# A change to a kernel

A Trainium2 kernel in raw Bass. Each change is traced through the code before it is run; then its result is given, and at the end why.

## The inputs

From the reference program:

~~~python
D_MODEL = 1024
BATCH = 1
SEQ = 2048
DEPTH = 1
DEC_BATCH = 1
DEC_SEQ = 32
PAST_LEN = 1024
CHUNK = 64
MIX_WIDTH = D_MODEL
SB_WIDTH = MIX_WIDTH // 2
SB_HEAD_DIM = 64
SB_HEADS = SB_WIDTH // SB_HEAD_DIM
POOL_WIDTH = MIX_WIDTH - SB_WIDTH
POOL_WINDOWS = (2, 4, 8, 16)
POOL_GROUPS = len(POOL_WINDOWS)
POOL_GC = POOL_WIDTH // POOL_GROUPS
POOL_HIST = max(POOL_WINDOWS) - 1
IN_WIDTH = 3 * SB_WIDTH + POOL_WIDTH
D_FF = -(-8 * D_MODEL // (3 * 256)) * 256
Q_BLOCK = 128
ALPHA = (2 * DEPTH) ** 0.25
BETA = (8 * DEPTH) ** -0.25
LN_EPS = 1e-5
kernel_name = "stickbreak_pool_hybrid_stream_step"
_drawn_inputs = setup_inputs
def setup_inputs(seed: int = 0) -> dict:
    key = jax.random.key(seed)
    ks = jax.random.split(key, 16)
    f32 = jnp.float32
    nrm = lambda k_, s: jax.random.normal(k_, s, f32)
    col_scale = jnp.concatenate([jnp.ones((2 * SB_WIDTH,), f32), jnp.full((SB_WIDTH,), BETA, f32),
                                 jnp.ones((POOL_WIDTH,), f32)])
    return {
        "x_prompt": nrm(ks[0], (BATCH, SEQ, D_MODEL)),
        "x_sample": nrm(ks[1], (DEC_BATCH, DEC_SEQ, D_MODEL)),
        "cache_k": nrm(ks[2], (DEC_BATCH, PAST_LEN, SB_HEADS, SB_HEAD_DIM)),
        "cache_v": nrm(ks[3], (DEC_BATCH, PAST_LEN, SB_HEADS, SB_HEAD_DIM)) * BETA,
        "state_pool": nrm(ks[4], (DEC_BATCH, POOL_HIST, POOL_WIDTH)),
        "w_in": nrm(ks[5], (D_MODEL, IN_WIDTH)) * (D_MODEL ** -0.5) * col_scale[None, :],
        "pool_w": nrm(ks[6], (POOL_GROUPS, POOL_GC, POOL_GC)) * (POOL_GC ** -0.5),
        "pool_scale": 1.0 + 0.02 * nrm(ks[7], (POOL_WIDTH,)),
        "w_out": nrm(ks[8], (MIX_WIDTH, D_MODEL)) * (MIX_WIDTH ** -0.5) * BETA,
        "ln1_g": 1.0 + 0.02 * nrm(ks[9], (D_MODEL,)),
        "ln1_b": 0.02 * nrm(ks[10], (D_MODEL,)),
        "w_gate": nrm(ks[11], (D_MODEL, D_FF)) * (D_MODEL ** -0.5),
        "w_up": nrm(ks[12], (D_MODEL, D_FF)) * (D_MODEL ** -0.5) * BETA,
        "w_down": nrm(ks[13], (D_FF, D_MODEL)) * (D_FF ** -0.5) * BETA,
        "ln2_g": 1.0 + 0.02 * nrm(ks[14], (D_MODEL,)),
        "ln2_b": 0.02 * nrm(ks[15], (D_MODEL,)),
    }
def setup_inputs(seed=0):
    import zlib
    import numpy as np
    out = dict(_drawn_inputs(seed))
    spreads = {}
    factors = {'cache_k': 20.968,
     'pool_scale': 22.05,
     'ln1_g': 2.813,
     'ln1_b': 2.873,
     'ln2_g': 8.238,
     'ln2_b': 8.231,
     'cache_v': 4.312}
    for name, (base, spread) in spreads.items():
        noise = np.random.default_rng([zlib.crc32(name.encode()), seed]).standard_normal(out[name].shape)
        drawn = base * np.exp(spread * noise) if base else spread * noise
        out[name] = __import__('jax').numpy.asarray(drawn.astype(out[name].dtype))
    for name, factor in factors.items():
        out[name] = (out[name] * factor).astype(out[name].dtype)
    return out
~~~

## The kernel

This version passes the check below. Parts that the changes do not touch are left out, as marked.

~~~python
import itertools
from collections import namedtuple
from contextlib import ExitStack, contextmanager
import concourse.bass as bass
from concourse import mybir
F32 = mybir.dt.float32
F32R = mybir.dt.float32r
ALU = mybir.AluOpType
ACT = mybir.ActivationFunctionType
P = 128
D = 1024
KD = D // P
SEQ = 2048
DEC = 32
TOK = SEQ + DEC
# ... lines 16 to 20 left out
HD = 64
HC = SBW // P
WINDOWS = (2, 4, 8, 16)
HIST = 15
# ... lines 25 to 29 left out
BLOCKS = 4
BT = 4
BW = BT * P
# ... lines 33 to 49 left out
ITEMS = list_items()
N = len(ITEMS)
BASE = [next(n for n in range(N) if ITEMS[n].block == b) for b in range(BLOCKS)] + [N]
def r32(ap):
    return ap.bitcast(F32)
def build(nc, x_prompt, x_sample, cache_k, cache_v, state_pool, w_in, pool_w, pool_scale, w_out,
# ... lines 56 to 61 left out
    sp = state_pool.rearrange("a t c -> (a t) c")
# ... lines 63 to 68 left out
    pp_out = pool_prompt.rearrange("a t c -> (a t) c")
# ... lines 70 to 73 left out
    mixT_d = nc.dram_tensor("mixT_scratch", [2, D, TOK], F32R).ap()
# ... lines 75 to 79 left out
    def sem(n):
        used.append(nc.alloc_semaphore(name=n))
        return used[-1]
# ... lines 83 to 94 left out
    def sb(ctx, n, shape, dt=F32):
        return ctx.enter_context(nc.sbuf_tensor(n, shape, dt))
    with top:
        passed = nc.alloc_semaphore(name="passed")
        bank = [top.enter_context(nc.psum_tensor(f"bank{i}", [P, 512], F32)) for i in range(8)]
# ... lines 100 to 133 left out
def stream(nc, ctx, sem, sb, passed, bank, ident, ident_r, mask_r, maskd_r, eps_t, qT_d, kT_d, kcT_d, vp_d, vs_d, vc_d,
           mixT_d, xp, xs, ck, cv, state, w_in, pool_w, pool_scale, w_out, ln1_g, ln1_b, w_gate, w_up, w_down,
           ln2_g, ln2_b, yp, ys, kp_out, vp_out, ks_out, vs_out, pp_out, ps_out):
    XW = BW + DEC
# ... lines 138 to 148 left out
    gain, bias = sb(ctx, "gain", [P, D]), sb(ctx, "bias", [P, D])
# ... lines 150 to 153 left out
        lo = sb(ctx, n, [P, *dims], F32R)
# ... lines 155 to 160 left out
    gw3_from = nc.sbuf_base - 8 * KD * P
# ... lines 162 to 192 left out
        hi, lo = piece(f"wo_hi{u}", (KD, QW)), piece(f"wo_lo{u}", (KD, QW))
# ... lines 194 to 205 left out
    SEEN = HIST + 1
    S0 = SEEN + BW + SEEN
# ... lines 208 to 210 left out
    def staging(b, main, d_room, nat_room):
        w, wide = (XW, S0 + DEC) if b == 0 else (BW, SEEN + BW)
        n = "first" if b == 0 else "later"
        return (main.tile(f"{n}_colu", (wide,), F32), [main.tile(f"{n}_lad{k}", (wide,), F32) for k in range(2)],
                [[main.tile(f"{n}_qk{u}{j}", (w,)) for j in range(2)] for u in range(2)],
                main.tile(f"{n}_col", (w,), F32), main.tile(f"{n}_vparts", (BT, 2, 2, HD)),
# ... lines 217 to 223 stand in the diff
    colu, lad, qk, col, vparts, d_parts, nat = ([x, y, y, y] for x, y in zip(
        staging(0, first_room, first_room, first_room), staging(1, weights_room, acc_s_room, slot3_room)))
    nat_s = first_room.tile("nat_s", (P,), F32, DEC)
    vparts_s = first_room.tile("vparts_s", (2, 2, HD), F32R, DEC)
    tails_first = first_room.tile("tails_first", (P,), F32, DEC)
    hist_in, pw_raw = first_room.tile("hist_in", (SBW,), F32, DEC), first_room.tile("pw_raw", (4, P), F32)
    hist, rcount = first_room.tile("hist", (4, SEEN), F32), first_room.tile("rcount", (SEEN,), F32)
    pw = [weights_room.tile(f"pw{j}", (4, P)) for j in range(2)]
# ... lines 232 to 238 stand in the diff
        return (n // 16, *CHUNKS[n % 16])
    def done_slot(n):
        m = n % 16
        return PS * (n // 16) + (6 + 2 * m if m < 2 else 62 + 2 * (m - 14) if m >= 14 else 4 * m + 4)
    done_at = {done_slot(n): n for n in range(NP)}
# ... lines 244 to 259 left out
    def evictions(b, n):
        if b == 0:
            return [(p_bank(0, n, slice(at0, at0 + w)), slice(at0, at0 + w)) for at0, w in parts_of(0, 2)]
        return [(p_bank(b, n, slice(0, BW)), slice(0, BW))]
# ... lines 264 to 268 left out
    def pair_of(n):
        b, kind, c = place(n)
        return 0 if kind == POOLED else 1 if kind == KEY else 1 - c % 2
    use_of, stored_before = {}, [[0], [0]]
    for n in range(NP):
        if place(n)[1] != VALUE:
            u = pair_of(n)
            use_of[n] = len(stored_before[u]) - 1
            stored_before[u].append(stored_before[u][-1] + (64 if n < 16 else 32))
    nat_use = {n: i for i, n in enumerate(n for n in range(NP) if place(n)[1] in (KEY, VALUE))}
# ... lines 279 to 284 stand in the diff
        return 4 * b + c
    def nat_stored_before(i):
# ... lines 287 to 289 left out
    XP = 4 * BLOCKS + 1
    def px_bank(b, t):
        return D_BANK if b or t % 2 == 0 else T_BANK
    def x_before(b):
        return 4 * b + (b > 0)
    w_loaded = [sem(f"w_loaded{u}") for u in range(3)]
# ... lines 296 to 304 stand in the diff
    pre_loaded, pre_done = [sem(f"pre_loaded{k}") for k in range(3)], sem("pre_done")
    parts_stored = [sem(f"parts_stored{u}") for u in range(2)]
    nat_stored, v_stored, tails_stored = sem("nat_stored"), sem("v_stored"), sem("tails_stored")
    kc_loaded, kc_turned, kc_hi, kc_lo, kc_stored = (sem(f"kc_{n}") for n in ("loaded", "turned", "hi", "lo", "stored"))
    vc_loaded, vc_hi, vc_lo, vc_stored = (sem(f"vc_{n}") for n in ("loaded", "hi", "lo", "stored"))
    k_loaded, v_loaded = ([sem(f"{n}_loaded{u}") for u in range(r)] for n, r in (("k", RK), ("v", RV)))
    q_loaded = [sem(f"q_loaded{u}") for u in range(2)]
    q_zeroed, z_parts, av_parts = sem("q_zeroed"), sem("z_parts"), sem("av_parts")
    z_done, beta_done, rest_done, left_done, carry_done, a_done, turn_done, aT_hi, aT_lo, av_done = (
        sem(f"a_{n}") for n in ("z", "beta", "rest", "left", "carry", "a", "turn", "aT_hi", "aT_lo", "av"))
    o_moved, o_sum, o_hi_done, o_lo_done, o_stored = (
        sem(f"o_{n}") for n in ("moved", "sum", "hi", "lo", "stored"))
    mixT_loaded, x_loaded, par_loaded = sem("mixT_loaded"), sem("x_loaded"), sem("par_loaded")
    wo_loaded = [sem(f"wo_loaded{u}") for u in range(2)]
    wo_hi, wo_lo, m_sums, m_added = (sem(n) for n in ("wo_hi", "wo_lo", "m_sums", "m_added"))
    bn, var, lnd, rs, centred, normed, shifted = (
        sem(f"n_{n}") for n in ("bn", "var", "ln", "rs", "centred", "normed", "shifted"))
    x_turned, x_hi, x_lo = (sem(f"x_{n}") for n in ("turned", "hi", "lo"))
    g_loaded = [sem(f"g_loaded{u}") for u in range(4)]
    d_loaded = [sem(f"d_loaded{u}") for u in range(2)]
    g_hi, g_lo, u_lo, d_hi, d_lo = (sem(n) for n in ("g_hi", "g_lo", "u_lo", "d_hi", "d_lo"))
    gate_up, sig, silu, prod, h_hi, h_lo, down, summed = (
        sem(f"f_{n}") for n in ("gate_up", "sig", "silu", "prod", "h_hi", "h_lo", "down", "sum"))
    y_stored, filled = sem("y_stored"), sem("filled")
    GU_BANK, D_BANK, Z_BANK, T_BANK, O_BANK = 0, 2, 4, 6, 7
# ... lines 330 to 382 left out
        return next(g for g, (lo, hi) in enumerate(SEGMENTS) if lo <= n < hi)
# ... lines 384 to 400 left out
    LN = [(1, 0), (1, 1), (2, 0), (1, 2), (2, 1), (1, 3), (2, 2), (2, 3)]
    ln_tiles = [sum(tiles_of(b) for _, b in LN[:i]) for i in range(len(LN) + 1)]
    def ln_index(which, b):
        return LN.index((which, b))
    SLOTS = 264
    FP = PS * BLOCKS
    ATTENTION, MIX = range(2)
# ... lines 408 to 420 stand in the diff
    def chunks(b):
        return [(0, BW)] if b < BLOCKS - 1 else [(0, XW // 2), (XW // 2, XW // 2)]
    def gu_bank(g, n):
        return bank[(GU_BANK if n == 0 else Z_BANK) + g]
    d_before = [2 * PAIRS * sum(tiles_of(a) for a in range(b)) for b in range(BLOCKS + 1)]
    def downs_done(b, p):
        return d_before[b] + 2 * tiles_of(b) * (p + 1)
    with nc.Block() as block:
        @block.sync
        def _(sp):
# ... lines 431 to 484 left out
            def store_o(g):
                it = ITEMS[group_last[g]]
                sp.wait_ge(o_lo_done, g + 1)
                for j, part in enumerate((o_hi, o_lo)):
                    if it.sample:
                        dst = mixT_d[j, it.head * HD:(it.head + 4) * HD, SEQ:TOK].rearrange("(h d) t -> d h t", h=4)
                        src = part[:, 0:4 * DEC].rearrange("d (h t) -> d h t", h=4)
                    else:
                        dst = mixT_d[j, it.head * HD:(it.head + 1) * HD, it.block * BW:(it.block + 1) * BW]
# ... lines 494 to 596 left out
            def store_y(b, t):
                sp.wait_ge(shifted, ln_tiles[ln_index(2, b)] + t + 1)
                dst = ys if t == BT else yp[b * BW + t * P:b * BW + (t + 1) * P, :]
# ... lines 600 to 627 left out
            def store_pooled(n):
                sp.wait_ge(pooled_lo, order_of(n, POOLED) + 1)
                store_pair(n, mixT_d, SBW + place(n)[2] * P)
            def store_natural(n):
                b, kind, c = place(n)
                dst, dst_s = (kp_out, ks_out) if kind == KEY else (vp_out, vs_out)
                sp.wait_ge(nat_done, nat_use[n] + 1)
                sp.dma_start(dst.rearrange("(t p) c -> p t c", p=P)[:, BT * b:BT * b + BT, c * P:(c + 1) * P], nat[b][:])\
                  .then_inc(nat_stored, 16)
                if b == 0:
                    sp.dma_start(dst_s[:, c * P:(c + 1) * P], nat_s[:]).then_inc(nat_stored, 16)
            def store_values(n):
                b, kind, c = place(n)
                sp.wait_ge(p_vlo, order_of(n, VALUE) + 1)
                for h in range(2):
                    sp.dma_start(r32(vp_d[2 * c + h, BT * b:BT * b + BT, :, :].rearrange("t p x -> p t x")),
                                 r32(vparts[b][:, :, h, :, :].rearrange("p t j d -> p t (j d)"))).then_inc(v_stored, 16)
                if b == 0:
                    sp.dma_start(r32(vs_d[2 * c:2 * c + 2, :, :].rearrange("h r x -> r h x")),
                                 r32(vparts_s[:].rearrange("p h j d -> p h (j d)"))).then_inc(v_stored, 16)
            def store_tails(b, c):
                sp.wait_ge(tails_done, c + 1 + 4 * (b > 0))
# ... lines 650 to 656 stand in the diff
                sp.dma_start(kin[:], ck[t * P:(t + 1) * P, :]).then_inc(kc_loaded, 16)
            def store_cached_keys(t):
                sp.wait_ge(kc_lo, t + 1)
                for j in range(2):
                    sp.dma_start(r32(kcT_d[j].rearrange("(c p) t -> p c t", p=P)[:, :, t * P:(t + 1) * P]),
                                 r32(kparts[:, j, :, :])).then_inc(kc_stored, 16)
            def load_cached_values(t):
                sp.wait_ge(kc_turned, t + 1)
                sp.dma_start(vin[:], cv[t * P:(t + 1) * P, :]).then_inc(vc_loaded, 16)
            def store_cached_values(t):
                sp.wait_ge(vc_lo, t + 1)
                sp.dma_start(r32(vc_d[:, t, :, :].rearrange("h p x -> p h x")),
                             r32(vparts_c[:].rearrange("p h j d -> p h (j d)"))).then_inc(vc_stored, 16)
# ... lines 670 to 685 stand in the diff
            load_px(0, 2)
# ... lines 687 to 691 left out
            sp.dma_start(hist_in[1:1 + HIST, :], state).then_inc(pre_loaded[0], 16)
# ... lines 693 to 696 left out
            for b in range(BLOCKS):
                for s in range(PS):
# ... lines 699 to 706 left out
                        load_gate(1)
# ... lines 708 to 720 stand in the diff
            load_gate(2)
# ... lines 722 to 761 left out
        def _(pe):
# ... lines 763 to 802 left out
            def values(u):
                it, cols = ITEMS[u], columns(u)
# ... lines 805 to 842 left out
            def mixing(b, m):
# ... lines 844 to 847 left out
                turned, weights = mixT, wo
# ... lines 849 to 865 left out
            def turn_x(b, t):
                pe.wait_ge(shifted, ln_tiles[ln_index(1, b)] + t + 1)
                if b:
                    pe.wait_ge(prod, 2 * PAIRS * b)
# ... lines 870 to 878 stand in the diff
                done = x_before(b) + t
# ... lines 880 to 882 left out
                if done > (b == 0):
                    pe.wait_ge(x_lo, done - (b == 0))
                if t == 0 and b:
                    pe.wait_ge(nat_done, 8 * b)
                    pe.wait_ge(pooled_lo, 4 * b)
# ... lines 888 to 891 left out
            def product(b, s):
# ... lines 893 to 896 left out
                if part == 0 and ks.start == 0:
# ... lines 898 to 901 left out
                    if n >= 2:
                        pe.wait_ge(p_evicted[n % 2], n // 2)
                if m < 2 and ks.start == 0 and len(parts) == 2:
                    pe.wait_ge(x_lo, x_before(b) + (2 if part == 0 else BT + (b == 0)))
# ... lines 906 to 911 left out
                    y.then_inc(p_done, 1)
# ... lines 913 to 919 stand in the diff
                    m = pe.transpose(bank[D_BANK][:, t * P:(t + 1) * P], col[b][:, t * P:(t + 1) * P], ident[:, :])
# ... lines 921 to 928 stand in the diff
                        pe.wait_ge(tails_done, c)
                    pe.transpose(bank[O_BANK][0:DEC, 0:P], colu[0][:, S0:S0 + DEC], ident[:, :]).then_inc(tails_turned, 1)
# ... lines 931 to 936 stand in the diff
                b, kind, c = place(n)
                i = order_of(n, POOLED)
# ... lines 939 to 946 stand in the diff
                if b == 0:
                    outs.append((bank[O_BANK][:, P:P + DEC], slice(BW + SEEN, BW + SEEN + DEC)))
                for out, cols in outs:
                    for x, (weight, j) in enumerate(((0, 0), (0, 1), (1, 0))):
                        m = pe.matmul(out, pw[weight][:, c, :], d_parts[b][j][:, cols], start=x == 0, stop=x == 2)
# ... lines 952 to 958 stand in the diff
            def turn_history():
# ... lines 960 to 964 left out
            def gate(b, p, e, g, i):
                pair = PAIRS * b + p
                L = 4 * pair + 2 * e + g
                if i == 0:
# ... lines 969 to 973 left out
                    if p == 0 and e == 0 and g == 0:
                        pe.wait_ge(x_lo, XP + BT * b + tiles_of(b))
                    if pair + e == 0:
                        pe.wait_ge(p_evicted[g], NP // 2)
# ... lines 978 to 986 left out
            def downs(b, p, d):
                pair = PAIRS * b + p
                t, half = divmod(d, 2)
                index = downs_done(b, p - 1) + d
# ... lines 991 to 1004 left out
            for b in range(BLOCKS):
                for s in range(PS):
# ... lines 1007 to 1018 left out
                    product(b, s)
# ... lines 1020 to 1032 stand in the diff
            for b in range(BLOCKS):
                for p in range(PAIRS):
# ... lines 1035 to 1054 left out
        def _(act):
            def attention(g, s):
                lo, hi = SEGMENTS[g]
                u = lo + s - AT_HI
                if lo <= u < hi:
                    cols = columns(u)
# ... lines 1061 to 1128 left out
            def hidden_hi(b, p, e):
# ... lines 1130 to 1132 left out
                act.activation(hT[e][0][:, 0:w], hT[e][2][:, 0:w], ACT.Copy).then_inc(h_hi, 1)
            def turned_hi(done, at, t):
                act.wait_ge(x_turned, done + 1)
                cols = cols_of(t) if t < BT else slice(BW, XW)
                for q in range(2):
                    src = bank[at + q][:, :].rearrange("p (k n) -> p k n", k=4)
                    m = act.activation(x1T[0][:, 4 * q:4 * q + 4, cols], src[:, :, rows_of(t)], ACT.Copy)
                m.then_inc(x_hi, 1)
            def weights_hi(n):
# ... lines 1142 to 1154 stand in the diff
                if stored_before[u][use_of[n]]:
# ... lines 1156 to 1174 stand in the diff
                        act.wait_ge(d_made, i)
                    if b in (0, BLOCKS - 1) and c:
                        act.wait_ge(tails_turned, c + 4 * (b > 0))
# ... lines 1178 to 1186 stand in the diff
                if order_of(n, VALUE):
                    act.wait_ge(v_stored, v_stored_before(order_of(n, VALUE)))
                src = bank[D_BANK][:, :].rearrange("p (t h d) -> p t h d", t=BT, h=2)
                m = act.activation(vparts[b][:, :, :, 0, :], src, ACT.Copy)
                if b == 0:
                    m = act.activation(vparts_s[:, :, 0, :],
                                       bank[T_BANK][0:DEC, 0:P].rearrange("p (h d) -> p h d", h=2), ACT.Copy)
                m.then_inc(p_vhi, 1)
            def differences_hi(n):
                b, kind, c = place(n)
                i = order_of(n, POOLED)
                act.wait_ge(d_made, i + 1)
                if i:
                    act.wait_ge(pooled, i)
                act.activation(d_parts[b][0][:], lad[b][(c + 1) % 2][:, 0:S0 + DEC - SEEN if b == 0 else BW], ACT.Copy)\
                   .then_inc(d_hi_done, 1)
# ... lines 1203 to 1207 left out
            def pool_hi(n):
# ... lines 1209 to 1218 left out
            def cached_keys_hi(t):
                act.wait_ge(kc_turned, t + 1)
                if t:
                    act.wait_ge(vc_stored, 16 * t)
                act.activation(kparts[:, 0, :, :].rearrange("p c n -> p (c n)"), bank[D_BANK + 1][:], ACT.Copy)\
                   .then_inc(kc_hi, 1)
# ... lines 1225 to 1228 left out
            for b in range(BLOCKS):
                for s in range(PS):
# ... lines 1231 to 1236 left out
                    if s == 1 and b == 0:
                        for t in (2, 3, BT):
                            turned_hi(t, px_bank(0, t), t)
                        weights_hi(2)
                    if s in (PS - 4, PS - 2):
                        turned_hi(x_before(b + 1) + (s - PS + 4) // 2, D_BANK, (s - PS + 4) // 2)
                    if S in done_at:
# ... lines 1244 to 1263 stand in the diff
                    more = pair + 1 < PAIRS * BLOCKS
                    for i in range(4):
# ... lines 1266 to 1315 left out
        def _(dve):
            def attention(g, s):
# ... lines 1318 to 1329 left out
                if lo <= u < hi:
                    cols = columns(u)
# ... lines 1332 to 1416 left out
            def add_down(b, p, d):
                t, half = divmod(d, 2)
                index = downs_done(b, p - 1) + d
                dve.wait_ge(down, index + 1)
# ... lines 1421 to 1423 left out
                else:
                    dve.wait_ge(summed, index - 2 * tiles_of(b) + 1)
                    m = dve.tensor_tensor(x, bank[D_BANK + index % 2][:], x, ALU.add)
                m.then_inc(summed, 1)
            def weights_lo(n):
                dve.wait_ge(w_hi, n + 1)
# ... lines 1430 to 1447 stand in the diff
                src = bank[D_BANK][:, :].rearrange("p (t h d) -> p t h d", t=BT, h=2)
                m = dve.tensor_tensor(vparts[b][:, :, :, 1, :], src, r32(vparts[b][:, :, :, 0, :]), ALU.subtract)
                if b == 0:
                    m = dve.tensor_tensor(vparts_s[:, :, 1, :], bank[T_BANK][0:DEC, 0:P].rearrange("p (h d) -> p h d", h=2),
                                          r32(vparts_s[:, :, 0, :]), ALU.subtract)
                m.then_inc(p_vlo, 1)
            def natural(n):
                b, i = n // 16, nat_use[n]
                dve.wait_ge(nat_turned, i + 1)
                if i:
                    dve.wait_ge(nat_stored, nat_stored_before(i))
                m = dve.tensor_copy(nat[b][:].rearrange("p t c -> p (t c)"), bank[D_BANK][:])
                if b == 0:
                    m = dve.tensor_copy(nat_s[:], bank[T_BANK][0:DEC, 0:P])
                m.then_inc(nat_done, 1)
            links = itertools.count(1)
# ... lines 1464 to 1495 stand in the diff
                dve.wait_ge(d_hi_done, order_of(n, POOLED) + 1)
                dve.tensor_tensor(d_parts[b][1][:], lad[b][(c + 1) % 2][:, 0:w], r32(d_parts[b][0][:]), ALU.subtract)\
                   .then_inc(d_lo_done, 1)
            def tails(b, c):
# ... lines 1500 to 1509 stand in the diff
                dve.wait_ge(pooled_hi, order_of(n, POOLED) + 1)
                outs = [(bank[D_BANK + 1][:, :], slice(0, BW))]
# ... lines 1512 to 1516 left out
                m.then_inc(pooled_lo, 1)
            def cached_keys_lo(t):
                dve.wait_ge(kc_hi, t + 1)
                dve.tensor_tensor(kparts[:, 1, :, :].rearrange("p c n -> p (c n)"), bank[D_BANK + 1][:],
                                  r32(kparts[:, 0, :, :].rearrange("p c n -> p (c n)")), ALU.subtract).then_inc(kc_lo, 1)
            def turned_lo(done, at, t):
                dve.wait_ge(x_hi, done + 1)
                cols = cols_of(t) if t < BT else slice(BW, XW)
                for q in range(2):
                    src = bank[at + q][:, :].rearrange("p (k n) -> p k n", k=4)
                    to = (slice(None), slice(4 * q, 4 * q + 4), cols)
                    m = dve.tensor_tensor(x1T[1][to], src[:, :, rows_of(t)], r32(x1T[0][to]), ALU.subtract)
                m.then_inc(x_lo, 1)
# ... lines 1530 to 1540 left out
            for b in range(BLOCKS):
                for s in range(PS):
# ... lines 1543 to 1552 left out
                    if S == 6:
# ... lines 1554 to 1560 left out
                        dve.tensor_copy(hist[:], bank[O_BANK][:, 0:4 * DEC].rearrange("p (g n) -> p g n", g=4)[:, :, 0:SEEN])\
                           .then_inc(hist_done, 1)
                        dve.wait_ge(hist_done, 1)
                    if s in (PS - 4, PS - 2):
# ... lines 1565 to 1591 stand in the diff
                    more = pair + 1 < PAIRS * BLOCKS
# ... lines 1593 to 1648 left out
        def _(pool):
# ... lines 1650 to 1695 left out
            def up_lo(L):
                pool.wait_ge(g_hi, L + 1)
                pool.tensor_tensor(gw[L % 4][1][:], gw[L % 4][2][:], r32(gw[L % 4][0][:]), ALU.subtract).then_inc(u_lo, 1)
            def down_lo(pair, e):
                pool.wait_ge(d_hi, 2 * pair + e + 1)
                pool.tensor_tensor(dw[e][1][:], dw[e][2][:], r32(dw[e][0][:]), ALU.subtract).then_inc(d_lo, 1)
# ... lines 1702 to 1704 left out
            def weights_lo(n):
                pool.wait_ge(w_hi, n + 1)
                hi, lo, raw = gw[(n + 2) % 3]
                pool.tensor_tensor(lo[:], raw[:], r32(hi[:]), ALU.subtract).then_inc(w_lo, 1)
            def cached_values(t):
                src = vin[:, :].rearrange("p (h d) -> p h d", h=HEADS)
                pool.wait_ge(vc_loaded, 16 * (t + 1))
                pool.wait_ge(kc_stored, 32 * (t + 1))
                pool.tensor_copy(vparts_c[:, :, 0, :], src).then_inc(vc_hi, 1)
                pool.wait_ge(vc_hi, t + 1)
                pool.tensor_tensor(vparts_c[:, :, 1, :], src, r32(vparts_c[:, :, 0, :]), ALU.subtract).then_inc(vc_lo, 1)
            pool.memset(hist_in[:], 0.0).then_inc(pre_done, 1)
            slot = itertools.count()
            for b in range(BLOCKS):
                for s in range(PS):
                    S = PS * b + s
# ... lines 1721 to 1728 stand in the diff
                    for i in range(4):
# ... lines 1730 to 1775 left out
~~~

## The check

Each version is built for the chip and then run in the instruction-level simulator with its race detector on. The run must end, and the outputs must be finite and agree with the reference within bounds. A version can fail by a data race, a semaphore race, a deadlock, NaN or inf, wrong values, a read of memory that it has not written, or a refusal by the build. The simulator fills memory that was never written with NaN and refuses most reads of bytes that still belong to an earlier tile.

## Change 1, to the kernel above

~~~diff
--- before.py
+++ after.py
@@ -217,7 +217,6 @@
                 [d_room.tile(f"{n}_d{j}", (wide - SEEN,)) for j in range(2)],
                 nat_room.tile(f"{n}_nat", (BT, P), F32))
     kin = slot3_room.tile("kin", (SBW,), F32)
-    tails_later = nc.alloc_sbuf_tensor_at("tails_later", [P, P], F32, offset=gw3_from)
     vin = nc.alloc_sbuf_tensor_at("vin", [P, SBW], F32, offset=gw3_from)
     kparts = slot3_room.tile("kparts", (2, HC, P))
     vparts_c = nc.alloc_sbuf_tensor_at("vparts_c", [P, HEADS, 2, HD], F32R, offset=gw3_from + 4 * SBW)
@@ -232,7 +231,7 @@
     pscale, halo = weights_room.tile("pscale", (4,), F32), weights_room.tile("halo", (4, SEEN), F32)
     KEY, POOLED, VALUE, QUERY = "kuvq"
     W_COLUMN = {QUERY: 0, KEY: 4, VALUE: 8, POOLED: 12}
-    CHUNKS = [(kind, c) for c in range(4) for kind in (KEY, POOLED, VALUE)] + [(QUERY, c) for c in range(4)]
+    CHUNKS = [(kind, c) for c in range(4) for kind in (POOLED, KEY, VALUE)] + [(QUERY, c) for c in range(4)]
     PS = 64
     NP = BLOCKS * len(CHUNKS)
     def place(n):
@@ -279,6 +278,11 @@
     pair_order = {n: i for i, n in enumerate(n for n in range(NP) if place(n)[1] in (KEY, QUERY))}
     def order_pair(n):
         return pair_order[n]
+    def used_before(uses, n):
+        return sum(x < n for x in uses)
+    KC_AT = [(b, s) for b in (1, 2, 3) for s in (20, 32, 44)][1:]
+    def cached_before(b, s):
+        return sum(x < (b, s) for x in KC_AT)
     def order_of(n, kind):
         b, k, c = place(n)
         assert k == kind
@@ -296,9 +300,9 @@
     x_in = [sem(f"x_in{t}") for t in range(BT + 1)]
     w_hi, w_lo, first_w_lo, p_done = sem("w_hi"), sem("w_lo"), sem("first_w_lo"), sem("p_done")
     p_evicted = [sem(f"p_evicted{u}") for u in range(2)]
-    p_hi, p_col, p_vhi, p_vlo, p_lo = sem("p_hi"), sem("p_col"), sem("p_vhi"), sem("p_vlo"), sem("p_lo")
+    p_vhi, p_vlo, p_lo = sem("p_vhi"), sem("p_vlo"), sem("p_lo")
     nat_turned, nat_done = sem("nat_turned"), sem("nat_done")
-    u_col, u_link, d_made, d_hi_done, d_lo_done = (sem(f"u_{n}") for n in ("col", "link", "d", "d_hi", "d_lo"))
+    u_link, d_made, d_hi_done, d_lo_done = (sem(f"u_{n}") for n in ("link", "d", "d_hi", "d_lo"))
     pooled, pooled_hi, pooled_lo = sem("pooled"), sem("pooled_hi"), sem("pooled_lo")
     tails_turned, tails_done, hist_turned = sem("tails_turned"), sem("tails_done"), sem("hist_turned")
     hist_done = sem("hist_done")
@@ -408,13 +412,13 @@
     SAMPLE_AT = BASE[2] - 6 - BASE[1]
     due = {}
     def spread(ticks, first, end):
-        weights = [4 if k == ATTENTION and g == 1 and SAMPLE_AT <= s <= SAMPLE_AT + 6 else 1 for k, g, s in ticks]
+        weights = [8 if k == ATTENTION and g == 1 and SAMPLE_AT <= s <= SAMPLE_AT + 6 else 1 for k, g, s in ticks]
         total, before = sum(weights), 0
         for tick, w in zip(ticks, weights):
             due.setdefault(first + before * (end - first) // total, []).append(tick)
             before += w
-    A_FROM = [74, 188, 430, 704]
-    M_FROM = [128, 346, 622, 956]
+    A_FROM = [72, 188, 456, 721]
+    M_FROM = [128, 372, 637, 956]
     for b in range(BLOCKS):
         spread([(ATTENTION, b, s) for s in range(A_STEPS[b])], A_FROM[b], M_FROM[b])
         spread([(MIX, b, s) for s in range(M_STEPS[b])], M_FROM[b], M_FROM[b] + (60 if b == 0 else 84))
@@ -650,7 +654,7 @@
                 if b == 0:
                     sp.dma_start(ps_out[:, c * P:(c + 1) * P], tails_first[DEC - HIST:DEC, :]).then_inc(tails_stored, 16)
                 else:
-                    sp.dma_start(pp_out[:, c * P:(c + 1) * P], tails_later[P - HIST:P, :]).then_inc(tails_stored, 16)
+                    sp.dma_start(pp_out[:, c * P:(c + 1) * P], bias[P - HIST:P, 0:P]).then_inc(tails_stored, 16)
             def load_cached_keys(t):
                 if t:
                     sp.wait_ge(vc_lo, t)
@@ -670,16 +674,18 @@
             def projection_stores(S):
                 if S - 1 in done_at and place(done_at[S - 1])[1] in (KEY, QUERY):
                     store_keys_or_queries(done_at[S - 1])
-                if S - 4 in done_at and place(done_at[S - 4])[1] in (KEY, VALUE):
-                    store_natural(done_at[S - 4])
-                if S - 4 in done_at and place(done_at[S - 4])[1] == VALUE:
-                    store_values(done_at[S - 4])
+                if S - 6 in done_at and place(done_at[S - 6])[1] == KEY:
+                    store_natural(done_at[S - 6])
+                if S - 7 in done_at and place(done_at[S - 7])[1] == VALUE:
+                    store_natural(done_at[S - 7])
+                if S - 5 in done_at and place(done_at[S - 5])[1] == VALUE:
+                    store_values(done_at[S - 5])
                 if S - 3 in done_at and place(done_at[S - 3])[1] == POOLED:
                     b, _, c = place(done_at[S - 3])
                     if b in (0, BLOCKS - 1):
                         store_tails(b, c)
-                if S - 8 in done_at and place(done_at[S - 8])[1] == POOLED:
-                    store_pooled(done_at[S - 8])
+                if S - 9 in done_at and place(done_at[S - 9])[1] == POOLED:
+                    store_pooled(done_at[S - 9])
             load_px(0, 0)
             load_w(0)
             load_px(0, 1)
@@ -708,13 +714,13 @@
                     projection_stores(S)
                     if b == 1 and s == 4:
                         begin_segment(0)
-                    if b in (1, 2) and (s - 6) % 12 == 0 and s < 54:
-                        load_cached_keys(4 * (b - 1) + (s - 6) // 12)
-                    if b in (1, 2) and s > 12 and (s - 13) % 12 == 0 and s < 60:
-                        store_cached_keys(4 * (b - 1) + (s - 13) // 12)
-                        load_cached_values(4 * (b - 1) + (s - 13) // 12)
-                    if b in (1, 2) and s > 12 and (s - 17) % 12 == 0 and s < 60:
-                        store_cached_values(4 * (b - 1) + (s - 17) // 12)
+                    if (b, s + 6) in KC_AT:
+                        load_cached_keys(KC_AT.index((b, s + 6)))
+                    if (b, s - 2) in KC_AT:
+                        store_cached_keys(KC_AT.index((b, s - 2)))
+                        load_cached_values(KC_AT.index((b, s - 2)))
+                    if (b, s - 6) in KC_AT:
+                        store_cached_values(KC_AT.index((b, s - 6)))
                     background(next(slot))
             for S in range(FP, FP + 2):
                 projection_stores(S)
@@ -870,9 +876,13 @@
                 else:
                     pe.wait_ge(nat_done, 8 * BLOCKS)
                     pe.wait_ge(pooled_lo, 4 * BLOCKS)
-                pe.wait_ge(x_lo, XP + BT * b + t)
+                if b == 0 and t == BT - 1:
+                    for u in range(2):
+                        pe.wait_ge(p_evicted[u], NP // 2)
+                else:
+                    pe.wait_ge(x_lo, XP + BT * b + t)
                 for k in range(KD):
-                    m = pe.transpose(bank[(GU_BANK if b else D_BANK) + k // 4][:, (k % 4) * P:(k % 4 + 1) * P],
+                    m = pe.transpose(bank[(GU_BANK if b or t == BT - 1 else D_BANK) + k // 4][:, (k % 4) * P:(k % 4 + 1) * P],
                                      tile(b, t)[:, k * P:(k + 1) * P], ident[:, :])
                 m.then_inc(x_turned, 1)
             def turn_px(b, t):
@@ -913,7 +923,7 @@
             def to_natural(n):
                 b, kind, c = place(n)
                 i = nat_use[n]
-                pe.wait_ge(p_col, i + 1)
+                pe.wait_ge(p_evicted[n % 2], n // 2 + 1)
                 if i:
                     pe.wait_ge(nat_done, i)
                 for t in range(BT):
@@ -921,8 +931,9 @@
                 if b == 0:
                     m = pe.transpose(bank[T_BANK][0:DEC, 0:P], col[b][:, BW:XW], ident[:, :])
                 m.then_inc(nat_turned, 1)
-            def turn_tails(b, c):
-                pe.wait_ge(u_col, 4 * b + c + 1)
+            def turn_tails(n):
+                b, kind, c = place(n)
+                pe.wait_ge(p_evicted[n % 2], n // 2 + 1)
                 if b == 0:
                     pe.wait_ge(hist_done, 1)
                     if c:
@@ -931,6 +942,7 @@
                 else:
                     if c:
                         pe.wait_ge(pooled_lo, 4 * b + c)
+                    pe.wait_ge(kc_lo, cached_before(b, done_slot(n) + 1 - PS * b))
                     pe.transpose(bank[D_BANK + 1][:, 0:P], colu[b][:, SEEN + BW - P:SEEN + BW], ident[:, :])\
                       .then_inc(tails_turned, 1)
             def pool_product(n):
@@ -939,8 +951,8 @@
                 pe.wait_ge(d_lo_done, i + 1)
                 if i:
                     pe.wait_ge(pooled_lo, i)
-                if b in (1, 2):
-                    pe.wait_ge(kc_lo, 4 * (b - 1) + c + 1)
+                if cached_before(b, done_slot(n) + 7 - PS * b):
+                    pe.wait_ge(kc_lo, cached_before(b, done_slot(n) + 7 - PS * b))
                 if b == BLOCKS - 1:
                     pe.wait_ge(tails_done, 4 + c + 1)
                 outs = [(bank[D_BANK + 1][:, :], slice(0, BW))]
@@ -952,7 +964,10 @@
                 m.then_inc(pooled, 1)
             def turn_cached_keys(t):
                 pe.wait_ge(kc_loaded, 16 * (t + 1))
-                pe.wait_ge(pooled_lo, 4 + t)
+                b, s = KC_AT[t]
+                pe.wait_ge(pooled_lo, 4 * b + (s - 8) // 12)
+                if b == BLOCKS - 1:
+                    pe.wait_ge(tails_done, 4 + (s + 4) // 12)
                 for c in range(HC):
                     m = pe.transpose(bank[D_BANK + 1][:, c * P:(c + 1) * P], kin[:, c * P:(c + 1) * P], ident[:, :])
                 m.then_inc(kc_turned, 1)
@@ -1020,13 +1035,15 @@
                     if S == 5:
                         turn_history()
                     if S - 1 in done_at and place(done_at[S - 1])[1] == POOLED and b in (0, BLOCKS - 1):
-                        turn_tails(b, place(done_at[S - 1])[2])
-                    if S - 2 in done_at and place(done_at[S - 2])[1] in (KEY, VALUE):
+                        turn_tails(done_at[S - 1])
+                    if S - 2 in done_at and place(done_at[S - 2])[1] == KEY:
                         to_natural(done_at[S - 2])
-                    if S - 3 in done_at and place(done_at[S - 3])[1] == POOLED and b in (1, 2):
-                        turn_cached_keys(order_of(done_at[S - 3], POOLED) - 4)
-                    if S - 6 in done_at and place(done_at[S - 6])[1] == POOLED:
-                        pool_product(done_at[S - 6])
+                    if S - 3 in done_at and place(done_at[S - 3])[1] == VALUE:
+                        to_natural(done_at[S - 3])
+                    if (b, s) in KC_AT:
+                        turn_cached_keys(KC_AT.index((b, s)))
+                    if S - 7 in done_at and place(done_at[S - 7])[1] == POOLED:
+                        pool_product(done_at[S - 7])
                     background(next(slot))
             turn_x(0, 2)
             turn_x(0, 3)
@@ -1142,13 +1159,13 @@
                 act.wait_ge(w_loaded[(n + 2) % 3], 16 * (n // 3 + 1))
                 hi, _, raw = gw[(n + 2) % 3]
                 act.activation(hi[:], raw[:], ACT.Copy).then_inc(w_hi, 1)
-            def whole(n):
-                i = nat_use[n]
-                if i:
-                    act.wait_ge(nat_turned, i)
+            def whole(n, scale):
+                if used_before(nat_use, n):
+                    act.wait_ge(nat_turned, used_before(nat_use, n))
+                if used_before(pair_order, n):
+                    act.wait_ge(p_lo, used_before(pair_order, n))
                 for src, cols in evictions(n // 16, n):
-                    m = act.activation(col[n // 16][:, cols], src, ACT.Copy)
-                m.then_inc(p_col, 1)
+                    m = act.activation(col[n // 16][:, cols], src, ACT.Copy, scale=scale)
                 return m
             def pair_hi(n, scale):
                 b, u = n // 16, pair_of(n)
@@ -1156,19 +1173,15 @@
                     act.wait_ge(parts_stored[u], stored_before[u][use_of[n]])
                 for src, cols in evictions(b, n):
                     m = act.activation(qk[b][u][0][:, cols], src, ACT.Copy, scale=scale)
-                m.then_inc(p_hi, 1)
+                return m
             def evict(n):
                 b, kind, c = place(n)
                 act.wait_ge(p_done, n + 1)
-                if kind == KEY:
-                    whole(n)
-                    pair_hi(n, 1.0)
-                elif kind == QUERY:
-                    pair_hi(n, HD ** -0.5)
+                if kind in (KEY, QUERY):
+                    whole(n, 1.0 if kind == KEY else HD ** -0.5)
+                    m = pair_hi(n, 1.0 if kind == KEY else HD ** -0.5)
                 elif kind == VALUE:
-                    whole(n)
-                    act.wait_ge(p_col, nat_use[n] + 1)
-                    act.sem_inc(p_evicted[n % 2], 1)
+                    m = whole(n, 1.0)
                 else:
                     i = order_of(n, POOLED)
                     if i:
@@ -1178,9 +1191,7 @@
                     for src, cols in evictions(b, n):
                         for part, to in colu_cols(cols):
                             m = act.activation(colu[b][:, to], src[:, part], ACT.Copy)
-                    m.then_inc(u_col, 1)
-                    act.wait_ge(u_col, i + 1)
-                    act.sem_inc(p_evicted[n % 2], 1)
+                m.then_inc(p_evicted[n % 2], 1)
             def values_hi(n):
                 b, kind, c = place(n)
                 act.wait_ge(nat_turned, nat_use[n] + 1)
@@ -1244,20 +1255,20 @@
                         evict(done_at[S])
                     if S - 3 in done_at and done_at[S - 3] + 3 < NP:
                         weights_hi(done_at[S - 3] + 3)
-                    if S - 3 in done_at and place(done_at[S - 3])[1] == VALUE:
-                        values_hi(done_at[S - 3])
-                    if S - 3 in done_at and place(done_at[S - 3])[1] == POOLED:
-                        differences_hi(done_at[S - 3])
-                    if S - 4 in done_at and place(done_at[S - 4])[1] == POOLED and b in (1, 2):
-                        cached_keys_hi(order_of(done_at[S - 4], POOLED) - 4)
-                    if S - 7 in done_at and place(done_at[S - 7])[1] == POOLED:
-                        pool_hi(done_at[S - 7])
+                    if S - 4 in done_at and place(done_at[S - 4])[1] == VALUE:
+                        values_hi(done_at[S - 4])
+                    if S - 5 in done_at and place(done_at[S - 5])[1] == POOLED:
+                        differences_hi(done_at[S - 5])
+                    if (b, s - 1) in KC_AT:
+                        cached_keys_hi(KC_AT.index((b, s - 1)))
+                    if S - 8 in done_at and place(done_at[S - 8])[1] == POOLED:
+                        pool_hi(done_at[S - 8])
                     if b == BLOCKS - 1 and s == PS - 4:
                         gate_hi(0)
             evict(NP - 1)
             gate_hi(1)
             turned_hi(XP + 2, D_BANK, 2)
-            turned_hi(XP + 3, D_BANK, 3)
+            turned_hi(XP + 3, GU_BANK, 3)
             for b in range(BLOCKS):
                 for p in range(PAIRS):
                     pair = PAIRS * b + p
@@ -1430,18 +1441,10 @@
                 hi, lo, raw = gw[(n + 2) % 3]
                 dve.tensor_tensor(lo[:], raw[:], r32(hi[:]), ALU.subtract).then_inc(first_w_lo, 1)
             def pair_lo(n):
-                b, kind, c = place(n)
-                u = pair_of(n)
-                dve.wait_ge(p_hi, order_pair(n) + 1)
-                for src, cols in evictions(b, n):
-                    hi, lo = (qk[b][u][j][:, cols] for j in range(2))
-                    if kind == KEY:
-                        m = dve.tensor_tensor(lo, src, r32(hi), ALU.subtract)
-                    else:
-                        m = dve.scalar_tensor_tensor(lo, src, HD ** -0.5, r32(hi), ALU.mult, ALU.subtract)
-                m.then_inc(p_lo, 1)
-                dve.wait_ge(p_lo, order_pair(n) + 1)
-                dve.sem_inc(p_evicted[n % 2], 1)
+                b, u = n // 16, pair_of(n)
+                dve.wait_ge(p_evicted[n % 2], n // 2 + 1)
+                hi, lo = qk[b][u]
+                dve.tensor_tensor(lo[:], col[b][:], r32(hi[:]), ALU.subtract).then_inc(p_lo, 1)
             def values_lo(n):
                 b, kind, c = place(n)
                 dve.wait_ge(p_vhi, order_of(n, VALUE) + 1)
@@ -1464,32 +1467,31 @@
             def link(m):
                 m.then_inc(u_link, 1)
                 dve.wait_ge(u_link, next(links))
-            def differences(n):
+            def difference_step(n, x):
                 b, kind, c = place(n)
-                i = order_of(n, POOLED)
                 here, end = colu[b], S0 + DEC if b == 0 else SEEN + BW
-                if b == 0:
-                    link(dve.tensor_copy(here[:, S0 - SEEN:S0], hist[:, c, :]))
-                else:
-                    link(dve.tensor_copy(here[:, 0:SEEN], halo[:, c, :]))
-                dve.wait_ge(u_col, i + 1)
-                if b < BLOCKS - 1:
-                    link(dve.tensor_copy(halo[:, c, :], here[:, BW:SEEN + BW]))
-                src = here
-                for lv in range(c + 1):
-                    back, dst = 1 << lv, lad[b][lv % 2]
+                if x == 0:
+                    if b == 0:
+                        link(dve.tensor_copy(here[:, S0 - SEEN:S0], hist[:, c, :]))
+                    else:
+                        link(dve.tensor_copy(here[:, 0:SEEN], halo[:, c, :]))
+                    dve.wait_ge(p_evicted[n % 2], n // 2 + 1)
+                    if b < BLOCKS - 1:
+                        link(dve.tensor_copy(halo[:, c, :], here[:, BW:SEEN + BW]))
+                if x <= c:
+                    back, dst, src = 1 << x, lad[b][x % 2], lad[b][(x + 1) % 2] if x else here
                     link(dve.tensor_tensor(dst[:, 2 * back - 1:end], src[:, 2 * back - 1:end],
                                            src[:, back - 1:end - back], ALU.add))
-                    src = dst
-                d = lad[b][(c + 1) % 2]
-                m = dve.scalar_tensor_tensor(d[:, 0:end - SEEN], src[:, SEEN:end], 1.0 / WINDOWS[c], here[:, SEEN:end],
-                                             ALU.mult, ALU.subtract)
-                if b == 0:
-                    few = WINDOWS[c] - 1
-                    link(m)
-                    link(dve.tensor_tensor(d[:, 0:few], src[:, SEEN:SEEN + few], rcount[:, 0:few], ALU.mult))
-                    m = dve.tensor_tensor(d[:, 0:few], d[:, 0:few], here[:, SEEN:SEEN + few], ALU.subtract)
-                m.then_inc(d_made, 1)
+                if x == c + 1:
+                    src, d = lad[b][c % 2], lad[b][(c + 1) % 2]
+                    m = dve.scalar_tensor_tensor(d[:, 0:end - SEEN], src[:, SEEN:end], 1.0 / WINDOWS[c], here[:, SEEN:end],
+                                                 ALU.mult, ALU.subtract)
+                    if b == 0:
+                        few = WINDOWS[c] - 1
+                        link(m)
+                        link(dve.tensor_tensor(d[:, 0:few], src[:, SEEN:SEEN + few], rcount[:, 0:few], ALU.mult))
+                        m = dve.tensor_tensor(d[:, 0:few], d[:, 0:few], here[:, SEEN:SEEN + few], ALU.subtract)
+                    m.then_inc(d_made, 1)
             def differences_lo(n):
                 b, kind, c = place(n)
                 w = S0 + DEC - SEEN if b == 0 else BW
@@ -1500,10 +1502,12 @@
                 dve.wait_ge(tails_turned, c + 1 + 4 * (b > 0))
                 if c or b:
                     dve.wait_ge(tails_stored, 16 * (c + 4 * (b > 0)))
+                if b:
+                    dve.wait_ge(shifted, ln_tiles[1])
                 if b == 0:
                     dve.tensor_copy(tails_first[:], bank[O_BANK][0:DEC, 0:P]).then_inc(tails_done, 1)
                 else:
-                    dve.tensor_copy(tails_later[:], bank[D_BANK + 1][:, 0:P]).then_inc(tails_done, 1)
+                    dve.tensor_copy(bias[:, 0:P], bank[D_BANK + 1][:, 0:P]).then_inc(tails_done, 1)
             def pool_lo(n):
                 b, kind, c = place(n)
                 u = pair_of(n)
@@ -1565,27 +1569,30 @@
                         turned_lo(x_before(b + 1) + (s - PS + 4) // 2, D_BANK, (s - PS + 4) // 2)
                     if S in done_at and place(done_at[S])[1] in (KEY, QUERY):
                         pair_lo(done_at[S])
-                    if S in done_at and place(done_at[S])[1] == POOLED:
-                        differences(done_at[S])
+                    for x in range(5):
+                        if S - x in done_at and place(done_at[S - x])[1] == POOLED:
+                            difference_step(done_at[S - x], x)
                     if S - 2 in done_at and place(done_at[S - 2])[1] == POOLED and b in (0, BLOCKS - 1):
                         tails(b, place(done_at[S - 2])[2])
-                    if S - 3 in done_at and place(done_at[S - 3])[1] == VALUE:
-                        values_lo(done_at[S - 3])
-                    if S - 3 in done_at and place(done_at[S - 3])[1] in (KEY, VALUE):
-                        natural(done_at[S - 3])
-                    if S - 4 in done_at and place(done_at[S - 4])[1] == POOLED:
-                        differences_lo(done_at[S - 4])
-                        if b in (1, 2):
-                            cached_keys_lo(order_of(done_at[S - 4], POOLED) - 4)
-                    if S - 7 in done_at and place(done_at[S - 7])[1] == POOLED:
-                        pool_lo(done_at[S - 7])
+                    if S - 4 in done_at and place(done_at[S - 4])[1] == VALUE:
+                        values_lo(done_at[S - 4])
+                    if S - 5 in done_at and place(done_at[S - 5])[1] == KEY:
+                        natural(done_at[S - 5])
+                    if S - 6 in done_at and place(done_at[S - 6])[1] == VALUE:
+                        natural(done_at[S - 6])
+                    if S - 5 in done_at and place(done_at[S - 5])[1] == POOLED:
+                        differences_lo(done_at[S - 5])
+                    if (b, s - 1) in KC_AT:
+                        cached_keys_lo(KC_AT.index((b, s - 1)))
+                    if S - 8 in done_at and place(done_at[S - 8])[1] == POOLED:
+                        pool_lo(done_at[S - 8])
                     if b == BLOCKS - 1 and s == PS - 3:
                         gate_lo(0)
             pair_lo(NP - 1)
             dve.wait_ge(pooled, 4 * BLOCKS)
             dve.memset(acc_s[:], 0.0).then_inc(filled, 1)
             turned_lo(XP + 2, D_BANK, 2)
-            turned_lo(XP + 3, D_BANK, 3)
+            turned_lo(XP + 3, GU_BANK, 3)
             for b in range(BLOCKS):
                 for p in range(PAIRS):
                     pair = PAIRS * b + p
@@ -1721,8 +1728,8 @@
                     background(next(slot))
                     if S - 3 in done_at and done_at[S - 3] + 3 < NP:
                         weights_lo(done_at[S - 3] + 3)
-                    if S - 8 in done_at and place(done_at[S - 8])[1] == POOLED and b in (1, 2):
-                        cached_values(order_of(done_at[S - 8], POOLED) - 4)
+                    if (b, s - 5) in KC_AT:
+                        cached_values(KC_AT.index((b, s - 5)))
             for b in range(BLOCKS):
                 for p in range(PAIRS):
                     pair = PAIRS * b + p
~~~

### Trace

1. Hunks in order.
- `tails_later` goes; its bytes at `gw3_from` stay with `vin`.
- `CHUNKS` becomes POOLED, KEY, VALUE.
- `used_before`, `KC_AT` and `cached_before` are new.
- `p_hi`, `p_col` and `u_col` go.
- Sample weight and `A_FROM`/`M_FROM` change.
- Last tails go through `bias[:, 0:P]`.
- SP store slots and cached key/value slots move.
- `turn_x(0,3)` uses `GU_BANK`.
- PE waits become `p_evicted`; cached keys use banks 3 and `KC_AT`.
- ACT `whole`/`pair_hi`/`evict` now increment `p_evicted` from the last activation.
- `pair_lo` reads `col`.
- `differences` becomes `difference_step`.
- DVE, ACT and Pool slots move.

2. Slots from `done_slot`: m=0 gives 6, m=1 gives 8, then 12, 16, 20 and so on to 56, then 62 and 64. POOLED is at 6, 16, 28, 40; KEY at 8, 20, 32, 44; VALUE at 12, 24, 36, 48; QUERY at 52, 56, 62, 64.

3. Does `col` survive until its readers are done? `whole(n)` waits `nat_turned` and `p_lo` for the number of earlier users. For n=2 that is 1 and 1 (n=1). For n=63 it is `p_lo` 31, supplied by `pair_lo(62)` at slot 254. `pair_lo` waits `p_evicted[n % 2] >= n // 2 + 1`, which the last ACT instruction raises; ACT is strict FIFO. `col` is F32 holding the scaled source, so `col - hi` is the old low part. Two SBUF operands from partition 0 are legal on VectorE.

4. Is `difference_step` the old ladder? For c=0: x=0 writes `lad[0]`, x=1 writes `d=lad[1]`. For c=3: x=0..3 write lad 0, 1, 0, 1, and x=4 reads `lad[1]` and writes `lad[0]`. `range(5)` reaches x=4. Each sum passes through `link`. `differences_lo` at +5 waits `d_hi_done`, hence `d_made`. The next chunk starts ten or more slots later, after that wait. At slot 6 the `hist` copy and `dve.wait_ge(hist_done, 1)` stand before x=0.

5. `KC_AT` has nine entries less one: (1,32), (1,44), (2,20), (2,32), (2,44), (3,20), (3,32), (3,44). Eight tiles of 128 cover 1024. Bank 3 in block 3: tail at 7, product at 13 (`tails_done` 5), tail at 17 (`pooled_lo` 13), cached at 20 (`pooled_lo` 12+1=13, `tails_done` 4+2=6), product at 23 (`kc_lo` 6). At 44 the values are 15 and 8, and the product at 47 waits `kc_lo` 8. Block 1: cached at 32 waits 4+2=6; the product at 35 waits 1. The next block's `turn_px` waits `pooled_lo` 4b, which includes the (b,44) tile. No cycle appears.

6. Bank 2: KEY `to_natural` at 10, `natural` at 13; VALUE at 15, `values_hi/lo` at 16, `natural` at 18; next KEY at 22 waits `nat_done` 2. Stores follow at 14, 17 and 19. The last natural value of a block is at 54, before the x turns at 60.

7. `turn_x(0,3)` writes banks 0 and 1 after both `p_evicted` counts reach 32. ACT and DVE read `GU_BANK` for XP+3. `gate` at p=e=g=0 waits `x_lo` XP+4, so the banks are read out first. `evict(63)` precedes `gate_hi(1)` on ACT, so no cycle.

8. `bias`: `tails` in block 3 (slot 200 onward) waits `shifted >= ln_tiles[1]`; the block 0 mix is issued by slot 188. Is `bias` reloaded for (1,1), and does that load wait `tails_stored` 128? Those lines are left out. The mix of block 1 begins at 372, long after the last tail near 234. This remains unresolved by the print, as does the wait guarding `gw[3]` against the later `vparts_c`.

9. Bank 7 (`O_BANK`) in block 0. PE writes tails with `pe.transpose(bank[O_BANK][0:DEC, 0:P], ...)`; `pool_product` writes `bank[O_BANK][:, P:P + DEC]`, read back for the pooled outputs by ACT and DVE. In `turn_tails` with b=0 the waits are `p_evicted`, `hist_done` and `tails_done >= c`; none is `pooled_lo`. Is the tail of c=1 ordered after `pool_lo` of c=0?
- Product c=0 is at PE slot 13, `pool_hi` at ACT 14, `pool_lo` at DVE 14.
- Tail c=1 is at PE slot 17. It waits `p_evicted[1] >= 2`, raised by ACT's `evict(3)` at 16. ACT had run `pool_hi` at 14, so ACT's read is ordered.
- DVE: PE's `to_natural(2)` at 15 waits `nat_done` 1, raised at DVE slot 13, before slot 14. `tails_done` 1 is from slot 8. `evict(3)` waits `d_made` 1, from DVE slot 7. `whole(2)` waits `p_lo` 1, from slot 8.
- No printed wait carries DVE slot 14 to PE slot 17.

10. What ordered it before? POOLED c=0 ended at 8, with `pool_lo` at 15. The c=1 tail was at PE 21, and `product(5)`, starting in the slot before, waited `p_evicted[1] >= 2`, which DVE then raised after `pair_lo(3)` at slot 16. The change moved that increment to ACT, removing the DVE edge.

11. Other trips: the c=2 tail is at 29, `pool_lo` at 24; `to_natural(5)` at 27 waits `nat_done` 3, from DVE slot 25, so it is ordered. c=3 follows the same spacing. Only c=1 is exposed, because the first two chunks are two slots apart.

12. Consequence: columns 0..127 against 128..159 are different bytes, but the same bank and quadrant 0. The Trainium skill's PSUM page says a TensorE write and a VectorE access to one bank and quadrant collide whatever the columns. In time, three slots of products lie between, so actual overlap is unlikely; only a check of ordering by bank would report it.

13. Schedule: 372+84=456, 637+84=721, 956+84=1040, all consistent. The sample ticks stand near the end of segment 1, before 372, after the last cached store at 242. `first_room` now keeps `col[0]` until slot 64; SP waits on the low part of n=15 before the segment loads at 68. Other engines' writes there are in left-out lines.

14. Weighing: arithmetic, counts and deadlock order hold. The one gap found in printed lines is step 9, the lost DVE-to-PE order on bank 7. The `bias` reuse in step 8 is a second possible race, less certain. The forecast is a data race of the bank kind, with a considerable chance of passing if only overlapping bytes or overlapping times count.

Verdict before the run: it fails with a data race (chance of passing: 48 in 100).

### Result

The version failed with a data race.

~~~text
PsumBankConflict: PSUM bank conflict (core 0): PE WRITE(bank7) and the earlier DVE READ(bank7) both use PSUM bank 7, partitions 0-31, and nothing orders them: the earlier instruction is DVE instruction #57 and engine PE is only synchronized with DVE instructions through #55.
Prior Instruction I-24043 : DVE TensorScalarPtr out=[dt.float32r@first_qk01_142_set+512:[[544, 128], [1, 32]]] in=[dt.float32@bank7_set+128:[[512, 128], [1, 32]], dt.float32@pscale_171_set:[[4, 128], [1, 1]], dt.float32@first_qk00_141_set+512:[[544, 128], [1, 32]]] op0=AluOpType.mult reverse0=False op1=AluOpType.subtract reverse1=False apply_transpose=False is_tensor_scalar_addr=False is_scalar_tensor_tensor=True is_tensor_tensor_scan=False negate_second_output=False  update:S[pooled_lo]++1
Current Instruction I-2534 :  PE Matmult wait:S[tails_done]>=1 out=[dt.float32@bank7_set:[[512, 32], [1, 128]]] in=[dt.float32@ident_set:[[128, 128], [1, 128]], dt.float32@first_colu_138_set+544:[[576, 128], [1, 32]]] start_tensor_calc=True stop_tensor_calc=True is_transpose=True tile_size=(128, 32) tile_position=(0, 0)  update:S[tails_turned]++1
~~~

## Trying a fix

Step 9 found this: PE I-2534 is the c=1 tail into `bank7`, waiting `tails_done` 1; DVE I-24043 (#57, synchronized only through #55) is `pool_lo` of c=0, raising `pooled_lo`. The tail needs `pooled_lo` at c. Step 8's `bias` store likely needs a wait too.

~~~diff
--- before.py
+++ after.py
@@ -725,4 +725,5 @@
             for S in range(FP, FP + 2):
                 projection_stores(S)
+            sp.wait_ge(tails_stored, 128)
             load_gate(2)
             for b in range(BLOCKS):
@@ -938,4 +939,5 @@
                     pe.wait_ge(hist_done, 1)
                     if c:
+                        pe.wait_ge(pooled_lo, c)
                         pe.wait_ge(tails_done, c)
                     pe.transpose(bank[O_BANK][0:DEC, 0:P], colu[0][:, S0:S0 + DEC], ident[:, :]).then_inc(tails_turned, 1)
~~~

`pooled_lo` reaches c at DVE slots 14, 24 and 36, before the tails at PE slots 17, 29 and 41, so the bank is ordered without a cycle. Eight tail stores give `tails_stored` 128, and SP has issued them all before the new wait. That wait protects `bias` only if its reload is issued by SP afterwards, which is likely but left out. Other hidden conflicts in left-out lines remain the main risk. Chance of passing: 75 in 100.

The patched version passed the check.

The patched version passed and was not run on a chip. `pe.wait_ge(pooled_lo, c)` cures the bank fault and makes the wait for `tails_done` beside it redundant, since `tails` precedes `pool_lo` on DVE. `sp.wait_ge(tails_stored, 128)` rests on left-out reload lines. It holds SP's later issues until the last tail is stored, and no run shows that it was needed.

## Why change 1 failed

The rule is bank times quadrant: the Trainium skill's PSUM page says that accesses by two engines there at the same time raise a collision even on disjoint columns. Step 10 names what likely protected the tail before, but the reorder of `CHUNKS` loses that edge even without the move in `pair_lo`. In the old order n=3 was a KEY chunk. The new `CHUNKS` order makes it POOLED, whose increment the old `evict` also gave to ACT, and puts the tail before `product(5)` starts. No run on a chip shows whether the two accesses would overlap in time.

The trace in hindsight. Step 9 decided it, and step 12 names the bank and quadrant rule. The slots and the `nat_done` 3 edge for chunk 2 hold. Step 10 rests partly on left-out lines of `product`, and it does not name the reorder of `CHUNKS`. Step 8's `bias` doubt rested on left-out reload lines. The patched version keeps that reuse and adds a wait for it, so its pass does not settle whether the reload was already ordered. The `gw[3]` guard of step 8 and the `first_room` writes of step 13 also rest on left-out lines. The patch does not touch them, and the check reported nothing there.

To carry over. When an eviction or release increment moves from one engine to another, or a reorder puts an instruction ahead of a wait that stood before it, list every access of the old engine that the wait covered only through program order. Check that each conflicting access still has a wait that covers it. In PSUM, accesses by two engines to one bank and quadrant conflict even where the columns differ.
